# A change to a kernel

A Trainium2 kernel in Tile. Each change is traced through the code before it is run; then its result is given, and at the end why.

## The inputs

From the reference program:

~~~python
D_MODEL = 1024
BATCH = 1
SEQ = 512
DEPTH = 1
CHUNK = 64
Q_BLOCK = 128
EPS = 1e-6
D_FF = 2816
N_MOD = 9
GDN_HEADS = 4
GDN_DK = 128
GDN_DV = 128
CONV_K = 4
MLA_HEADS = 4
MLA_NOPE = 128
MLA_ROPE = 64
MLA_V = 128
MLA_Q_LORA = 384
MLA_KV_LORA = 256
ROPE_BASE = 10000.0
GDN_WIDTH = GDN_HEADS * GDN_DV
MLA_WIDTH = MLA_HEADS * MLA_V
MIX_WIDTH = GDN_WIDTH + MLA_WIDTH
IN_SPLITS = (GDN_HEADS * GDN_DK,
             GDN_HEADS * GDN_DK,
             GDN_WIDTH,
             GDN_WIDTH,
             GDN_HEADS,
             GDN_HEADS,
             MLA_Q_LORA,
             MLA_KV_LORA,
             MLA_ROPE)
N_IN = sum(IN_SPLITS)
IN_OFFSETS = tuple(int(o) for o in np.cumsum(IN_SPLITS)[:-1])
kernel_name = "hybrid_gdn_mla_macaron_adaln_block"
~~~

The reference program's inputs, by name, type and shape:

~~~text
x: float32 [1, 512, 1024]
c: float32 [1, 1024]
positions: int32 [1, 512]
w_ada: float32 [1, 1024, 9216]
b_ada: float32 [1, 9216]
ffn1_w_in: float32 [1, 1024, 5632]
ffn1_w_out: float32 [1, 2816, 1024]
w_in: float32 [1, 1024, 2760]
gdn_conv_w: float32 [1, 4, 1536]
gdn_a_log: float32 [1, 4]
gdn_dt_bias: float32 [1, 4]
gdn_norm_w: float32 [1, 128]
mla_q_norm_w: float32 [1, 384]
mla_w_uq: float32 [1, 384, 768]
mla_kv_norm_w: float32 [1, 256]
mla_w_ukv: float32 [1, 256, 1024]
qkn_q_nope: float32 [1, 128]
qkn_q_rope: float32 [1, 64]
qkn_k_nope: float32 [1, 128]
qkn_k_rope: float32 [1, 64]
mla_out_norm_w: float32 [1, 128]
w_out: float32 [1, 1024, 1024]
ffn2_w_in: float32 [1, 1024, 5632]
ffn2_w_out: float32 [1, 2816, 1024]
~~~

## The kernel

This version passes the check below. Parts that the changes do not touch are left out, as marked.

~~~python
import math
from contextlib import contextmanager
import numpy as np
import concourse.bass as bass
import concourse.tile as tile
from concourse import mybir
from concourse.masks import make_identity
from concourse._compat import with_exitstack
F32 = mybir.dt.float32
F32R = mybir.dt.float32r
I32 = mybir.dt.int32
AF = mybir.ActivationFunctionType
# ... lines 13 to 26 left out
def drain(*gens):
    gens = list(gens)
    while gens:
# ... lines 30 to 32 left out
class Side:
    def __init__(self, wide=1):
        self.todo, self.open, self.wide, self.at = [], [], wide, 0
    def add(self, *gens):
        self.todo.extend(gens)
    def step(self, n=1):
        for _ in range(n):
            while len(self.open) < self.wide and self.todo:
                self.open.append(self.todo.pop(0))
            if not self.open:
                return
            self.at %= len(self.open)
            if next(self.open[self.at], "end") == "end":
                self.open.pop(self.at)
            else:
                self.at += 1
    def flush(self):
        while self.open or self.todo:
            self.step()
class Rates:
    def __init__(self, sides, rates):
        self.sides, self.rates, self.at = sides, rates, 0
    def step(self, n=1):
        self.at += n
        for side, r in zip(self.sides, self.rates):
            side.step(int(self.at * r + .01) - int((self.at - n) * r + .01))
class Block:
# ... lines 60 to 90 left out
    def traced(self):
# ... lines 92 to 94 left out
        found += every[next(k for k in reversed(range(len(every))) if every[k] is last) + 1:]
# ... lines 96 to 108 left out
    def matmuls_in_order(self, after=None):
        self.loose = set()
        with self.traced() as block:
            yield
        for i in block:
            if i.engine == mybir.EngineType.PE and i.name not in self.loose:
                if after:
                    self.follow(i, after)
                after = i.name
        self.last_mm = after
# ... lines 119 to 131 left out
    def rsqrt(self, v, n, y=None, t=None):
        nc = self.nc
        y = self.small(n, "ry", bufs=6) if y is None else y
# ... lines 135 to 137 left out
        t = self.small(n, "rt") if t is None else t
# ... lines 139 to 199 left out
    def prefetch(self, n):
        while len(self.ready) < n and self.specs:
# ... lines 202 to 514 left out
    def ffn1(self):
# ... lines 516 to 525 left out
        def units(f0, f1):
            for f in range(f0, f1):
                ps = []
                for _ in range(2):
# ... lines 530 to 532 left out
                    side.step()
                    ps.append(p)
                side.step(1)
                consts.step()
# ... lines 537 to 545 left out
    def down(self, act, gate, norm):
# ... lines 547 to 566 left out
        for t in range(last):
            if t == 1:
                self.masks()
            for i, _ in enumerate(parts(t, full)):
                side.step((2, 1, 2)[i])
# ... lines 572 to 712 left out
    def ffn2_rest(self, ps):
# ... lines 714 to 722 left out
        tasks, fill = {}, {}
# ... lines 724 to 734 left out
        def down(k0, m, start, rate):
# ... lines 736 to 763 left out
            for t in range(KT):
                for k in range(m):
                    fill.setdefault(at(t * m + k), []).append(lambda t=t, k=k: k_step(t, k))
# ... lines 767 to 845 left out
        for s in range(0, stop + 13):
# ... lines 847 to 850 left out
            for go in fill.pop(s, []):
# ... lines 852 to 854 left out
        assert not fill
# ... lines 856 to 951 left out
    def masks(self):
# ... lines 953 to 958 left out
        g.affine_select(out=self.emask, in_=self.emask, pattern=[[1, P]], compare_op=ALU.is_ge, fill=-200.0, base=0,
                        channel_multiplier=-1)
        self.triu = next(room)
        g.affine_select(out=self.triu, in_=self.ones, pattern=[[1, P]], compare_op=ALU.is_ge, fill=0.0, base=0,
# ... lines 963 to 965 left out
        g.affine_select(out=dv, in_=self.ones.rearrange("p (j i) -> p j i", i=16), pattern=[[-16, 8], [0, 16]],
                        compare_op=ALU.is_ge, fill=0.0, base=0, channel_multiplier=1)
        g.affine_select(out=dv, in_=dv, pattern=[[16, 8], [0, 16]], compare_op=ALU.is_ge, fill=0.0, base=15,
# ... lines 969 to 971 left out
        g.affine_select(out=mv, in_=self.ones.rearrange("p (j i) -> p j i", i=16), pattern=[[-16, 8], [0, 16]],
                        compare_op=ALU.is_ge, fill=0.0, base=-16, channel_multiplier=1)
        g.affine_select(out=mv, in_=mv, pattern=[[16, 8], [0, 16]], compare_op=ALU.is_ge, fill=0.0, base=31,
# ... lines 975 to 981 left out
    def sincos(self, ang):
        nc, v = self.nc, self.nc.vector
        two_pi = 2.0 * math.pi
        cs, rest = [], two_pi
        for bits in (9, 20, 32, 44):
            c = math.floor(rest * 2.0 ** bits) / 2.0 ** bits
            cs.append(c)
            rest -= c
# ... lines 990 to 1034 left out
    def dense_units(self, n, side, steps, finish, tied=False):
        if tied:
            self.prefetch(2)
        for i in range(n):
            u, p = self.ready.pop(0) if tied else self.next_unit(), self.acc()
            for k in range(0, 8, 2):
                self.dense(p, u, self.h, k0=k, k1=k + 2)
                side.step(steps)
# ... lines 1043 to 1049 left out
    def latents(self, nb):
# ... lines 1051 to 1056 left out
        def gather(ps):
            parts, acc = [], None
            for p in ps:
# ... lines 1060 to 1062 left out
                if acc is None:
# ... lines 1064 to 1231 left out
    def squares(self, ft, keep=None):
        nc = self.nc
        ss = self.const([P, 16], s="l2")
        for p in range(NB):
# ... lines 1236 to 1238 left out
            if keep is not None:
# ... lines 1240 to 1325 left out
    def inverse(self, p):
# ... lines 1327 to 1339 left out
        py = self.aux()
# ... lines 1341 to 1352 left out
        py, y = self.aux(), self.slot(s="Y")
# ... lines 1354 to 1380 left out
        py, y = self.aux(), self.slot(s="Y")
# ... lines 1382 to 1393 left out
        self.inv[p] = un
    def solve(self, p, vT):
# ... lines 1396 to 1399 left out
        u = self.inv[p]
# ... lines 1401 to 1407 left out
            self.kd[p] = self.slot(s="kd")
            self.mul(h4(self.kd[p]), h4(kt), self.bc(self.kcd[:, c4], 4), nc.gpsimd)
        yield
        pu = self.aux()
        for h in range(4):
            nc.tensor.matmul(pu[:, hs(h)], u[:, hs(h)], vb[:, hs(h)], start=True, stop=True)
        self.us[p] = self.slot(s="uu")
        nc.scalar.copy(self.us[p], pu)
        yield
        if p == 0:
            self.wk[p] = True
            return
        pw = self.aux()
        for h in range(4):
            nc.tensor.matmul(pw[:, hs(h)], kbg[:, hs(h)], u[:, hs(h)], start=True, stop=True)
        self.wk[p] = self.slot(s="w")
        nc.scalar.copy(self.wk[p], pw)
    def recur(self, p):
        nc = self.nc
        h4 = lambda x: x.rearrange("p (h d) -> p h d", h=4)
        hs = lambda h: slice(h * P, (h + 1) * P)
        S, last = self.S, p == NB - 1
        ts = slice(p * P, (p + 1) * P)
        o = self.slot(s="o")
        if S is None:
            vn = self.us[p]
        else:
            pw = self.aux()
            for h in range(4):
                nc.tensor.matmul(pw[:, hs(h)], self.wk[p][:, hs(h)], S[:, hs(h)], start=True, stop=True)
            vn = self.slot(s="vn")
            nc.vector.tensor_tensor(out=vn, in0=self.us[p], in1=pw, op=ALU.subtract)
            if not last:
                sg = self.slot(s="Sg")
                self.mul(h4(sg), h4(S), self.bc(self.gl[:, 4 * p:4 * p + 4], 4), nc.gpsimd)
            pq = self.aux()
            for h in range(4):
                nc.tensor.matmul(pq[:, hs(h)], self.qT[h][:, ts], S[:, hs(h)], start=True, stop=True)
            for h in range(4):
                nc.scalar.activation(o[:, hs(h)], pq[:, hs(h)], AF.Copy, scale=self.eG[:, 4 * p + h:4 * p + h + 1])
        yield
        if not last:
            pst = self.aux()
            for h in range(4):
                nc.tensor.matmul(pst[:, hs(h)], self.kd[p][:, hs(h)], vn[:, hs(h)], start=True, stop=True)
            self.S = self.slot(s="S")
            if S is None:
                nc.vector.tensor_copy(self.S, pst)
            else:
                nc.vector.tensor_tensor(out=self.S, in0=sg, in1=pst, op=ALU.add)
        po = self.aux()
        for h in range(4):
            nc.tensor.matmul(po[:, hs(h)], self.qk[p][:, hs(h)], vn[:, hs(h)], start=True, stop=True)
        if S is None:
            nc.scalar.copy(o, po)
        else:
            nc.vector.tensor_tensor(out=o, in0=o, in1=po, op=ALU.add)
        self.o[p] = o
        yield
    def gated_out(self, p):
        nc = self.nc
        ss = self.small(4, "gs")
        self.head_squares(self.o[p], ss)
        ve = self.small(4, "ve")
        nc.vector.scalar_tensor_tensor(out=ve, in0=ss, scalar=1.0 / P, in1=self.oe[:, 4 * p:4 * p + 4], op0=ALU.mult,
                                       op1=ALU.add)
        r = self.rsqrt(ve, 4)
        yield
        on = self.head_scale(self.o[p], r)
        yield
        j = self.vcol["gdn_norm_w"]
        pt = self.aux()
        for h in range(4):
            nc.tensor.transpose(pt[:, h * P:(h + 1) * P], on[:, h * P:(h + 1) * P], self.ident)
        m = self.slot(s="mf")
        ts = slice(p * P, (p + 1) * P)
        for h in range(4):
            hs = slice(h * P, (h + 1) * P)
            mh, ml = self.mixed[h]
            nc.vector.scalar_tensor_tensor(out=m[:, hs], in0=pt[:, hs], scalar=self.cwT[:, j:j + 1],
                                           in1=self.zT[h][:, ts], op0=ALU.mult, op1=ALU.mult)
            nc.scalar.copy(mh[:, ts], m[:, hs])
            nc.vector.tensor_tensor(out=ml[:, ts], in0=m[:, hs], in1=mh[:, ts].bitcast(F32), op=ALU.subtract)
        yield
    def head_squares(self, o, ss):
        sq = self.slot(s="hn")
        self.nc.scalar.activation(sq, o, AF.Square)
        self.nc.vector.tensor_reduce(out=ss, in_=sq.rearrange("p (h d) -> p h d", h=4), axis=AX.X, op=ALU.add)
    def head_scale(self, o, r):
        on = self.slot(s="on")
        h4 = lambda x: x.rearrange("p (h d) -> p h d", h=4)
        self.mul(h4(on), h4(o), self.bc(r, 4))
        return on
    def head_tiles(self, tiles, gain):
        pt = self.aux()
        for b in range(NB):
            self.nc.tensor.transpose(pt[:, b * P:(b + 1) * P], tiles[b], self.ident)
        t = self.slot(s="nT")
        self.nc.scalar.activation(t, pt, AF.Copy, scale=gain)
        return t
    def prep_q(self, q):
        nc = self.nc
        room = self.slot(s="sq3")
        s3, ve = room[:, :48], room[:, 48:80]
        for b in range(NB):
            for g in range(2):
                c = 6 * (2 * b + g)
                s = self.slot(s="aqq")
                nc.scalar.activation(s[:, :384], q[b][g][:, :384], AF.Square)
                nc.vector.tensor_reduce(out=s3[:, c:c + 6], in_=s[:, :384].rearrange("p (e d) -> p e d", e=6), axis=AX.X,
                                        op=ALU.add)
            if b % 2:
                yield
        s3 = s3.rearrange("p (q e) -> p q e", e=3)
        nc.vector.tensor_tensor(out=ve[:, :16], in0=s3[:, :, 0], in1=s3[:, :, 1], op=ALU.add)
        nc.vector.tensor_scalar(out=ve[:, :16], in0=ve[:, :16], scalar1=1.0 / 128, scalar2=EPS, op0=ALU.mult, op1=ALU.add)
        nc.vector.tensor_scalar(out=ve[:, 16:], in0=s3[:, :, 2], scalar1=1.0 / 64, scalar2=EPS, op0=ALU.mult, op1=ALU.add)
        r = self.rsqrt(ve, 32, room[:, 80:112], room[:, 112:144])
        rqn, rqr = r[:, :16], r[:, 16:]
        qr = []
        for b in range(0, NB, 2):
            x = self.slot(s="qrx").rearrange("p (b h c) -> p b h c", b=2, h=4)
            for e in range(2):
                for g in range(2):
                    qv = q[b + e][g][:, :384].rearrange("p (h d) -> p h d", h=2)[:, :, 128:]
                    c = 4 * (b + e) + 2 * g
                    self.mul(x[:, e, 2 * g:2 * g + 2, :], qv, self.bc(rqr[:, c:c + 2], 2, 64))
            o = self.slot(s="qro")
            tb = lambda t: t[:, b:b + 2, :].unsqueeze(2).to_broadcast([P, 2, 4, 64])
            self.rope(o.rearrange("p (b h c) -> p b h c", b=2, h=4), x, tb(self.rope_c["q"]), tb(self.rope_s["q"]))
            qr += [o[:, :256], o[:, 256:]]
            yield
        for g in range(2):
            pt = self.aux()
            for b in range(NB):
                nc.tensor.transpose(pt[:, b * P:(b + 1) * P], qr[b][:, g * P:(g + 1) * P], self.ident)
            t = self.slot(s="qrT")
            nc.scalar.copy(t, pt)
            self.qrT.append(t)
        for b in range(NB):
            for g in range(2):
                for e in range(2):
                    qv, c = q[b][g][:, 192 * e:192 * e + P], 4 * b + 2 * g + e
                    nc.scalar.activation(qv, qv, AF.Copy, scale=rqn[:, c:c + 1])
        yield
        for h in range(4):
            c = (h % 2) * 192
            self.qnT.append(self.head_tiles([q[b][h // 2][:, c:c + P] for b in range(NB)], self.gqn))
            yield
    def prep_k(self, kn):
        nc = self.nc
        sk_n = self.const([P, 16], s="skn")
        kr = self.kab[:, :288].rearrange("p (b c) -> p b c", b=NB)[:, :, :64]
        s = self.slot(s="krq")
        sv = s[:, :256].rearrange("p (b c) -> p b c", b=NB)
        nc.scalar.activation(sv, kr, AF.Square)
        ss = self.small(4, "krs")
        nc.vector.tensor_reduce(out=ss, in_=sv, axis=AX.X, op=ALU.add)
        rr = self.rms_cols(ss, 4, 64)
        kx = self.slot(s="krx")
        xv = kx[:, :256].rearrange("p (b c) -> p b c", b=NB)
        self.mul(xv, kr, self.bc(rr, 4, 64))
        ko = self.slot(s="kro")
        ov = ko.rearrange("p (b e c) -> p b e c", b=NB, e=2)
        self.rope(ov[:, :, 0, :], xv, self.rope_c["k"], self.rope_s["k"])
        nc.vector.tensor_copy(ov[:, :, 1, :], ov[:, :, 0, :])
# ... lines 1574 to 1605 left out
    def attend(self, i, g, v):
# ... lines 1607 to 1611 left out
        for p, h in zip(ps, heads):
            if self.ao[h] is None:
                self.ao[h] = self.slot(s="ao")
                self.al[h] = self.const([P, NB], s="al")
            nc.tensor.matmul(p[:, :n], self.qnT[h][:, ts], self.knT[h][:, :n], start=True, stop=False)
        for e, p in enumerate(ps):
            rp = slice(64 * e, 64 * e + 64)
            nc.tensor.matmul(p[:, :n], self.qrT[g][rp, ts], self.krT[rp, :n], start=False, stop=True,
                             tile_position=(64 * e, 0))
        pr = []
        for p, h in zip(ps, heads):
            nc.vector.memset(p[0:64, n - 64:n], -1.0e30)
            m = self.small(1, "mx")
            nc.vector.tensor_reduce(out=m, in_=p[:, :n], axis=AX.X, op=ALU.max, negate=True)
            pr.append(self.slot(s="pr"))
            self.table(pr[-1][:, :n], p[:, :n], AF.Exp, bias=m, accum_out=self.al[h][:, i:i + 1])
        yield
        both = 2 * n <= NT
        pT = []
        for e in range(2):
            if e == 0 or not both:
                pt = self.aux()
            at = e * n if both else 0
            for b in range(i + 1):
                nc.tensor.transpose(pt[:, at + b * P:at + (b + 1) * P], pr[e][:, b * P:(b + 1) * P], self.ident)
            if both and e == 0:
                continue
            t = self.slot(s="pT")
            nc.scalar.copy(t[:, :at + n], pt[:, :at + n])
            pT += [t[:, :n], t[:, n:]] if both else [t]
            yield
        po = self.aux()
        for e, h in enumerate(heads):
            for b in range(i + 1):
                nc.tensor.matmul(po[:, e * P:(e + 1) * P], pT[e][:, b * P:(b + 1) * P], v[b][:, h * P:(h + 1) * P],
                                 start=(b == 0), stop=(b == i))
            nc.scalar.copy(self.ao[h][:, ts], po[:, e * P:(e + 1) * P])
            yield
        self.left[g] -= 1
        if self.left[g] == 0:
            for h in heads:
                yield from self.attended(h)
                yield
    def attended(self, h):
        nc = self.nc
        ss, ve = self.small(4, "as"), self.small(4, "ve")
        nc.vector.scalar_tensor_tensor(out=ve, in0=self.al[h], scalar=EPS, in1=self.al[h], op0=ALU.mult, op1=ALU.mult)
        self.head_squares(self.ao[h], ss)
        nc.vector.scalar_tensor_tensor(out=ve, in0=ss, scalar=1.0 / P, in1=ve, op0=ALU.mult, op1=ALU.add)
        r = self.rsqrt(ve, 4)
        yield
        on = self.head_scale(self.ao[h], r)
        pt = self.aux()
        for i in range(NB):
            nc.tensor.transpose(pt[:, i * P:(i + 1) * P], on[:, i * P:(i + 1) * P], self.ident)
        yield
        j = self.vcol["mla_out_norm_w"]
        gain = self.cwT[:, j:j + 1]
        mh, ml = self.mixed[4 + h] = self.slot(F32R, "mh"), self.slot(F32R, "ml")
        nc.scalar.activation(mh, pt, AF.Copy, scale=gain)
        nc.vector.scalar_tensor_tensor(out=ml, in0=pt, scalar=gain, in1=mh.bitcast(F32), op0=ALU.mult, op1=ALU.subtract)
    def mixer(self, nb):
        nc, tc = self.nc, self.tc
        lat = self.latents(nb)
        self.dp = self.ctx.enter_context(tc.tile_pool(name="dp", bufs=1, space=bass.MemoryType.DRAM))
        sides = chain, deltas, att = Side(), Side(), Side()
        self.q = self.kv = None
        chain.add(self.lifts(*lat))
        self.ao, self.al, self.left, self.mixed = [None] * 4, [None] * 4, [NB] * 2, [None] * 8
        self.zT, kT, qT, vT = [], [], [], []
        def z_done(i, p):
            z = self.slot(s="z")
            done = nc.scalar.copy(z, p).ins
            self.zT.append(z)
            return done
        def conv_done(ct0, dst):
            def f(i, p):
                dst.append(self.conv(p, ct0 + i))
            return f
        def silu(tiles):
            for t in tiles:
                self.table(t, t, AF.Silu)
        self.inv = [None] * NB
        self.kd, self.us, self.o, self.wk = ([None] * NB for _ in range(4))
        self.S = None
        def prepared():
            self.qrT, self.qnT, self.knT = [], [], []
            while self.q is None:
                yield
            yield from self.prep_q(self.q)
            while self.kv is None:
                yield
            k, v = self.kv
            yield from self.prep_k(k)
            att.wide = 2
            att.add(*(self.attend(i, g, v) for g in range(2) for i in range(NB)))
        att.add(prepared())
        self.dense_units(4, Rates(sides, (1, 0, 0.25)), 1, conv_done(4, kT))
        chain.flush()
        silu(kT)
        def bases():
            yield from self.base_blocks()
            inv = Side(wide=4)
            inv.add(*(self.inverse(p) for p in range(NB)))
            while inv.open or inv.todo:
                inv.step()
                yield
        chain.add(self.delta_k(kT), self.delta_a(kT), bases())
        self.dense_units(4, Rates(sides, (0.75, 0, 1.5)), 1, conv_done(0, qT))
        silu(qT)
        deltas.add(self.delta_qk(kT, qT), self.delta_q(qT))
        self.dense_units(4, Rates(sides, (0.75, 0.5, 1)), 1, conv_done(8, vT))
        silu(vT)
        def solving():
            solves = Side(wide=2)
            solves.add(*(self.solve(p, vT) for p in range(NB)))
            while solves.open or solves.todo:
                solves.step(2)
                yield
        chain.add(solving())
        self.dense_units(4, Rates(sides, (1, 0.75, 2)), 1, z_done, True)
        silu(self.zT)
        accum = self.slot(s="na")
        fill = Side()
        def others():
            while att.open or att.todo:
                att.step()
                yield
# ... lines 1740 to 1755 stand in the diff
            gated = Side(wide=NB)
            for p in range(NB):
                while self.wk[p] is None:
                    loosely(chain, 1)
                for _ in self.recur(p):
                    loosely(chain, 2)
                    loosely(rest, 4)
                    if not rest.open and not rest.todo:
                        fill.step(3)
                    gated.step(2)
                gated.add(self.gated_out(p))
                gated.step()
                if p == 1:
                    def half():
                        while len(gated.todo) + len(gated.open) > 2:
                            yield
                        yield from self.out_half(0, accum)
                    fill.add(half())
            while rest.open or rest.todo:
                loosely(rest, 1)
            fill.step(4)
            gated.flush()
            fill.flush()
            self.new_h()
            self.tm = [self.slot(s="tm") for _ in range(KT)]
            drain(self.out_half(1, accum, na))
            drain(na)
        return self.norm_half(1, accum, 6, True)
    def out_attended(self):
        nc = self.nc
        for t in range(KT):
            if t % 2 == 0:
                u = self.next_unit(ahead=1)
            p = self.acc()
            for k in range(4):
                self.dense(p, u[t % 2], self.mixed[4:], k0=k, k1=k + 1, last=3)
                if k < 3:
                    yield
            nc.vector.scalar_tensor_tensor(out=self.xT[t], in0=p, scalar=self.mod[5][:, t:t + 1], in1=self.xT[t],
                                           op0=ALU.mult, op1=ALU.add)
            yield
    def out_half(self, half, accum, na=None):
        nc = self.nc
        ts = slice(half * HALF, half * HALF + HALF)
        if half == 0:
            self.wide = []
        for t in range(KT):
            if half == 0 and t % 2 == 0:
                self.wide.append(self.next_unit(ahead=1 if t < 6 else 0))
            if half == 1 and t > 0 and t % 2 == 0:
                self.prefetch(t // 2)
            p = self.acc()
            self.dense(p, self.wide[t // 2][t % 2], self.mixed, ts, k1=4, last=3)
            yield
            nc.vector.scalar_tensor_tensor(out=self.xT[t][:, ts], in0=p[:, ts], scalar=self.mod[5][:, t:t + 1],
                                           in1=self.xT[t][:, ts], op0=ALU.mult, op1=ALU.add)
            self.square_in(t, ts, accum)
            if na and t in (1, 2, 5):
                next(na, None)
@with_exitstack
def tile_block(ctx, tc, ins, out):
    k = Block(ctx, tc, ins, out)
    k.plan_units()
    k.setup()
    act = k.ffn1()
    nb = k.down(act, k.mod[2], 3)
    nb = k.mixer(nb)
    k.late_exit()
    k.ffn2(nb)
_INS = ['x', 'c', 'positions', 'w_ada', 'b_ada', 'ffn1_w_in', 'ffn1_w_out', 'w_in', 'gdn_conv_w', 'gdn_a_log',
        'gdn_dt_bias', 'gdn_norm_w', 'mla_q_norm_w', 'mla_w_uq', 'mla_kv_norm_w', 'mla_w_ukv', 'qkn_q_nope',
        'qkn_q_rope', 'qkn_k_nope', 'qkn_k_rope', 'mla_out_norm_w', 'w_out', 'ffn2_w_in', 'ffn2_w_out']
def kernel(**inputs):
    import numpy as _np
    import concourse.bacc as _bacc
    from concourse.bass_utils import run_bass_kernel_spmd as _run
    nc = _bacc.Bacc("TRN2", target_bir_lowering=False, num_devices=1)
    arrays, ins = {}, {}
    for name in _INS:
        a = _np.ascontiguousarray(inputs[name])
        arrays[f"in_{name}"] = a
        ins[name] = nc.dram_tensor(f"in_{name}", a.shape, mybir.dt.from_np(a.dtype), kind="ExternalInput").ap()
    out = nc.dram_tensor("out_x", (1, NT, D), F32, kind="ExternalOutput").ap()
    with tile.TileContext(nc) as tc:
        tile_block(tc, ins, out)
    r = _run(nc, [arrays], core_ids=[0])
    return r.results[0]["out_x"]
~~~

## The check

Each version is built for the chip and then run in the instruction-level simulator with its race detector on. The run must end, and the outputs must be finite and agree with the reference within bounds. A version can fail by a data race, a semaphore race, a deadlock, NaN or inf, wrong values, a read of memory that it has not written, or a refusal by the build. The simulator fills memory that was never written with NaN and refuses most reads of bytes that still belong to an earlier tile. Tile gives a tile its slot at its first write; tiles of one tag take their slots in the order in which the code first writes them, while other ready work may be reordered; a deadlock over slots is found when the kernel is built. The race detector takes semaphore waits and drains, with what follows from them, as order. Queue order serves between TensorE's matmuls and transposes, except in the row-tile case below; on another engine it does not order a compute instruction's write after an earlier compute instruction's read, whatever the distance. It also counts as data races, when nothing orders them, two engines on one PSUM bank and 32-partition quadrant, reads included; two matmuls from different row tiles of one tiling mode into one bank and quadrant; and two Pool instructions in which different Q7 cores both read or both write the same 16 partitions, the cores being counted from each operand's start partition. A wait on an engine's compute instruction covers its earlier compute instructions. Most reads of SBUF or PSUM bytes last written under another tensor's name are refused, padding included.

## Change 1, to the kernel above

~~~diff
--- before.py
+++ after.py
@@ -1740,16 +1740,19 @@
             fill.add(self.out_attended())
         rest = Side(wide=3)
         rest.add(others())
-        while self.wk[1] is None or deltas.open or deltas.todo:
-            chain.step(2)
-            deltas.step()
-            rest.step(4)
-            if not rest.open and not rest.todo:
-                fill.step(1)
         def loosely(side, n):
             with self.traced() as block:
                 side.step(n)
             self.loose.update(i.name for i in block)
+        with self.matmuls_in_order():
+            turn = 0
+            while self.wk[1] is None or deltas.open or deltas.todo:
+                chain.step(1)
+                loosely(deltas, 1)
+                loosely(rest, 4)
+                turn += 1
+                if not rest.open and not rest.todo and (self.inv[-1] is None or turn % 2):
+                    fill.step(1)
         na = self.norm_half(0, accum, 6, True)
         self.mixed[:4] = [(self.slot(F32R, "mh"), self.slot(F32R, "ml")) for _ in range(4)]
         with self.matmuls_in_order():
~~~

### Trace

1. Hunk, in order.
 - The old loop `chain.step(2)`, `deltas.step()`, `rest.step(4)`, `fill.step(1)` is removed. It had no wait or edge of its own.
 - `loosely` is moved text; its body is unchanged.
 - A `with self.matmuls_in_order():` now encloses the loop.
 - `chain` advances by 1 per trip, `deltas` by 1 and `rest` by 4, the latter two through `loosely`.
 - `turn` is a new counter, and `fill` is gated by `self.inv[-1] is None or turn % 2`.
 - No tile shape, tag, operand or index expression changes. What changes is the code order of existing instructions (hence first-write order in PSUM `aux`/`acc` and SBUF `slot` tags) and extra edges between TensorE instructions.

2. Names. `loosely` reads `self.traced`, `self.loose` and `i.name`. Is `self.loose` set before the first call? `matmuls_in_order` begins with `self.loose = set()` before its `yield`, and the first `loosely` is inside the `with`. The second `with` resets the set, which is harmless because the first block's names were consumed on exit. `self.inv` is `[None] * NB` and `self.inv[p] = un` fills it, so `self.inv[-1]` is legal. `turn` is a Python integer. Nothing is unbound.

3. Termination of the Python loop. The condition is `self.wk[1] is None or deltas.open or deltas.todo`.
 - Trip 1: chain takes one step, deltas one, rest four; `turn` becomes 1.
 - A middle trip: `solving()` runs `solves.step(2)` over two open generators, so one chain step still advances both solves. `self.wk[0] = True` comes for p = 0; for p = 1 `self.wk[p] = self.slot(s="w")` comes after the third resume.
 - Last trip: `wk[1]` is set and deltas is empty.
 Could chain wait on deltas, or the reverse, in a cycle? `Side.step` always advances open generators, and each trip advances every one of these sides. At half the chain rate the loop needs up to twice the trips, and still ends.
 If `wk[1]` is set while later solves remain, the recurrence loop has `while self.wk[p] is None: loosely(chain, 1)`, which finishes them.

4. `fill` gate. With rest drained, fill runs each trip while `inv[-1]` is None, then on odd `turn` only. Can fill read `mixed[4:]` before it exists? `rest` holds `others()`, which ends only when att has no open or queued generator. Each head's `self.mixed[4 + h] = ...` is written in `attended`, reached through `yield from self.attended(h)` inside att. At 4 att steps per trip the gate opens only after all four heads are written. Skipped trips are recovered by `fill.step(3)`, `fill.step(4)` and `fill.flush()`.

5. Does fill collide with the first four mixed tiles? `out_attended` uses `self.mixed[4:]` only. `self.mixed[:4] = ...` still follows the loop. The slice is taken at each `self.dense` call, and entries 4 to 7 are not replaced. Both `out_attended` and `out_half` read and write `self.xT[t]`. `half()` is added later to `fill`, whose width is 1, so code order remains attended first, then half 0. Tile tracks that in-place dependency.

6. Weight units. `out_attended` calls `self.next_unit(ahead=1)` for t = 0, 2, 4, 6 and `out_half(0)` takes the next four. Could an interleaved side take a unit out of turn? Printed chain code in `solve`, and `recur`, take none; the bodies of `inverse` and the deltas are partly left out. All 16 calls to `next_unit` for `dense_units` precede this loop. The relative order within fill is unchanged.

7. Ordering edges. For each traced TensorE instruction not in `loose`, `self.follow(i, after)` links it to the preceding one. Here the chained set is chain plus fill.
 Question: can an edge close a cycle? `block` is walked in trace order, so each edge points from an earlier instruction to a later one. Data dependencies also point forward in code. Slot waits follow first writes in code order and need releases whose readers, if the code order is feasible, are earlier. The union then has the code order as a valid topological order. So the edges add no cycle; only the new code order could.
 Nested tracing (`traced` inside `traced`) is already what the recurrence block does: `loosely` within `matmuls_in_order`. Lines 92 to 94 are only partly shown, but that nesting is the same shape.

8. Code order against PSUM slots. Which banks stay live across yields?
 - `solve`: `pu` and `pw` are copied out before the generator yields or ends: none live.
 - `attend`: score tiles are read before the yield; `pt` is copied before it; `po` is live across one yield. `attended` holds `pt` across one. With `att.wide = 2` that is at most two.
 - `out_attended`: one `acc` tile over three yields, width 1.
 - `inverse`: four wide; its PSUM bodies are left out.
 These bounds come from the widths, not the rates. Rates change only which phases meet. Att finishes earlier relative to chain, so fill's `acc` may meet `inverse` more. That is a separate allocator call from `aux`, and the pool sizes are not shown. No line shows an overrun.

9. SBUF slots. Slower chain means `kd`, `uu`, `w` are made later relative to attention; attention's `pr`, `pT`, `ao`, `mh`, `ml` are made earlier. A shared pool with too few slots could block in code order. The body of `slot` is left out, so this stays a residual risk. The solve products are deferred, which lowers their overlap with attention; inputs to inverse are held longer relative to attention, which raises it.

10. Races. Are waits removed by NoSync-like edges or by the new ordering? The edges only add order; Tile still derives every semaphore. The row-tiled score matmuls, `tile_position=(64 * e, 0)`, write `ps[0]` and `ps[1]`, separate tiles. The Trainium skill's PSUM page says different row tiles may not use one bank at once, and that a bank × quadrant is the unit of collision; two live tiles do not share a bank. The first pair's `start=True` matmul over the full rows and its `start=False` follower keep their existing dependency; being loose is the state they had before, when no order block existed here.

11. Accumulation groups. `out_attended` spreads one `acc` group over four fill steps, with other matmuls between. The `first_mm` clearing reaches only the bank it writes, and the interposed tiles hold other banks. Partial sums survive.

12. `self.last_mm` is set on exit of the first block and again on exit of the second, so later readers see the second value as before. The arithmetic on each tensor is untouched, so values do not shift.

13. Weighing. Names, loop end, gate, edges and groups close. The riskiest new point is the altered code order feeding the slot allocator, with chain and fill matmuls tied; `if i.engine == mybir.EngineType.PE and i.name not in self.loose` over a forward walk closes the edge part. The unseen pool sizes leave a smaller chance of a slot deadlock found at build. The forecast is a pass.

Verdict before the run: it passes the check (chance of passing: 75 in 100).

### Result

The version read memory that it had not written, or went out of bounds.

~~~text
RuntimeError: Attempt to read data for sbuf tensor mh1173_5844 (id: 938) accessed memory that's potentially conflicting with
  - vn768_4041 (line 78, id: 666)
  - T1135_5670 (line 78, id: 918)
~~~

## Trying a fix

The message refuses a read of `mh1173_5844` (id 938) because bytes of it last belong to `vn768_4041` (id 666) and `T1135_5670` (id 918). `out_half(0)` reads columns written by `gated_out(0)` and `gated_out(1)`. At p == 1, `gated_out(0)` has had five steps and ended; `gated_out(1)` has had one and writes `mh[:, ts]` on its third. Then `half()` tests for more than 2 open generators, which cannot hold. Only a still running `out_attended` ahead of it in `fill` hid this. Halving `chain.step(2)` to `chain.step(1)` adds trips, so `fill.step(1)` likely finishes `out_attended` early, and p == 2 reads before the write. The repair should wait for these two generators themselves; retuning rates would leave the hole. The other readers follow whole writes or `gated.flush()`.

~~~diff
--- before.py
+++ after.py
@@ -1770,6 +1770,7 @@
                 gated.step()
                 if p == 1:
+                    early = gated.open + gated.todo
                     def half():
-                        while len(gated.todo) + len(gated.open) > 2:
+                        while any(g in gated.open or g in gated.todo for g in early):
                             yield
                         yield from self.out_half(0, accum)
~~~

`early` holds every gated generator unfinished at p == 1, so `out_half(0)` starts only after blocks 0 and 1 of the mixed tiles are written. With all four added, the old count meant the same, so no new wait can stick: `gated.flush()` precedes `fill.flush()`. No tile or tag changes. The first half moves a few steps later, which shifts `acc` use slightly; a slot deadlock or another ordering fault hidden behind this read remains possible but unlikely. Chance of passing: 85 in 100.

The patched version passed the check.

The pass confirms that the early start of `out_half(0)` was the fault; the patched version was not run on a chip. The patch cures it and keeps change 1 whole. `gated_out(0)` was offered "five steps" and took four, the last of which ended it, so `early` holds only `gated_out(1)`. It gives up any start between block 1's writes and its generator's end. Adding `half()` at p == 2 should also serve. The loop's added fill steps were a guess.

## Why change 1 failed

The rule is in the code and the message: code order must write a column before reading it.

`out_attended` takes 33 steps (8 × 4 yields, then the end). With rest drained, fill steps 13 to 15 of the recurrence are the first `fill.step(3)` at p = 2, ahead of the `gated.step(2)` in which `gated_out(1)` writes its columns. So 19 or more fill steps in the earlier loop put `half()` there; the count itself is not run.

On a chip (not run), the code puts the read before the write, so stale bytes would enter the output.

The trace in hindsight. Step 5 is where it fell short. Its sentence "`half()` is added later to `fill`, whose width is 1, so code order remains attended first, then half 0" holds, but it settles only the order of the two fill jobs. The step never tested the guard inside `half()` against `gated_out`. Step 4 called skipped trips "recovered" and treated the amount of fill progress as harmless. Step 12's "values do not shift" and step 13's pass fall with it.

Step 6 also miscounts: the z call passes `True` for `tied`, so it pops `self.ready`. The printed calls make 12 uses of `next_unit` and 4 pops. The slot deadlock left as a risk in steps 9 and 13 did not appear, and the patched version does not have it either.

To carry over. When a change alters how fast interleaved generators advance, test each polling guard at the earliest moment it can be evaluated. A guard that counts jobs still queued need not prove finished writes when it can be met before all the jobs are added, as here.
